# A change to a kernel

A Trainium2 kernel in raw Bass. Each change is traced through the code before it is run; then its result is given, and at the end why.

## The inputs

From the reference program:

~~~python
D_MODEL = 1024
BATCH = 1
SEQ = 256
DEPTH = 1
HEAD_DIM = 64
RWKV_HEADS = 8
RWKV_WIDTH = RWKV_HEADS * HEAD_DIM
ATT_HEADS = 8
ATT_WIDTH = ATT_HEADS * HEAD_DIM
IDX_HEADS = 8
IDX_DIM = 64
DECAY_RANK = 64
AAA_RANK = 64
GATE_RANK = 128
MAX_TOPK = 256
Q_BLOCK = 128
ROPE_THETA = 10000.0
D_FF = ((8 * D_MODEL // 3 + 255) // 256) * 256
NORM_EPS = 1e-6
LNX_EPS = 64e-5
RWKV_COLS = 3 * RWKV_WIDTH + DECAY_RANK + AAA_RANK + GATE_RANK
ATT_COLS = 3 * ATT_WIDTH
IDX_COLS = IDX_HEADS * IDX_DIM + IDX_DIM + IDX_HEADS
GATE_COLS = 2 * D_MODEL
IN_COLS = RWKV_COLS + ATT_COLS + IDX_COLS + GATE_COLS
GDN_HEADS = 8
GDN_DK = 128
GDN_DV = 128
GDN_CONV = 4
GDN_CHUNK = 64
DIL_PATTERN = ((128, 1), (512, 4), (2048, 16))
DIL_HEADS_PER_GROUP = 4
DIL_HD = 128
DIL_BLOCK = 128
N_EXPERTS = 64
TOP_K = 8
N_GROUPS = 8
TOPK_GROUPS = 4
D_EXPERT = 256
D_SHARED = 256
ROUTE_SCALE = 2.5
MOE_TOKEN_BLOCK = 512
EPS = 1e-6
GDN_QK_W = GDN_HEADS * GDN_DK
GDN_V_W = GDN_HEADS * GDN_DV
def setup_inputs(seed=0):
    out = dict(first_inputs(seed))
    for name, value in second_inputs(seed + 1).items():
        if name != "x":
            out[name + "_2"] = value
    return out
def setup_inputs(seed=0):
    import zlib
    import numpy as np
    out = dict(_drawn_inputs(seed))
    spreads = {}
    factors = {'k_k': 4.288,
     'lnx_b': 3.96,
     'g_mix_2': 2.706,
     'gdn_norm_g_2': 3.918,
     'dil_q_norm_g_2': 5.75,
     'dil_k_norm_g_2': 4.901}
    for name, (base, spread) in spreads.items():
        noise = np.random.default_rng([zlib.crc32(name.encode()), seed]).standard_normal(out[name].shape)
        drawn = base * np.exp(spread * noise) if base else spread * noise
        out[name] = __import__('jax').numpy.asarray(drawn.astype(out[name].dtype))
    for name, factor in factors.items():
        out[name] = (out[name] * factor).astype(out[name].dtype)
    return out
~~~

## The kernel

This version passes the check below. Parts that the changes do not touch are left out, as marked.

~~~python
from contextlib import ExitStack
import numpy as np
import concourse.bass as bass
from concourse import mybir
F32 = mybir.dt.float32
F32R = mybir.dt.float32r
ACT = mybir.ActivationFunctionType
ALU = mybir.AluOpType
AX = mybir.AxisListType
P = 128
D = 1024
S = 256
KD = D // P
TB = S // P
HEADS = 8
HD = 64
RW = HEADS * HD
RT = RW // P
DFF = 2816
# ... lines 20 to 28 left out
SLOTS = 6
SLOT = 2048
CH = 256
# ... lines 32 to 58 left out
def constants():
# ... lines 60 to 65 left out
    for level in range(6):
        half = 1 << level
        pair = (sh // (2 * half) == th // (2 * half)) & (sh // half % 2 == 0) & (th // half % 2 == 1)
# ... lines 69 to 75 left out
    parts.append(("before", np.tile((np.arange(8)[None, :] < np.arange(8)[:, None]).reshape(1, 64), (P, 1))))
# ... lines 77 to 82 left out
    at = 0
    for name, a in parts:
        CONST[name] = (at, a.shape[1])
        at += a.shape[1]
    return np.concatenate([a.astype(np.float32) for _, a in parts], 1)
GROUPS_OF_SIGNALS = {
# ... lines 89 to 98 stand in the diff
                      ("qk_var", 1), ("head_var", 1), ("variance_4", 1)],
    "dve_logs": [("soft_abs", 1), ("soft_one", 1), ("kd_log", 1)],
    "act_exps": [("rate_exp", 1), ("soft_exp", 1), ("soft_ln", 1), ("kd_ready", 1)],
# ... lines 102 to 138 left out
def build(nc, fp, out):
    ctx = ExitStack()
    with ctx:
        def sb(name, shape):
            return ctx.enter_context(nc.sbuf_tensor(name, shape, F32))
        def sb_two(name, shape):
# ... lines 145 to 147 left out
            return plain, ctx.enter_context(nc.sbuf_tensor(f"{name}_r", shape, F32R))
        sems = {}
        def sig(name):
            name = IN_GROUP.get(name, (name, 0))[0]
            if name not in sems:
                sems[name] = ctx.enter_context(nc.semaphore(name))
            return sems[name]
        def reached(name, n):
            return sig(name), n + IN_GROUP.get(name, (name, 0))[1]
        ncst = fp["consts"].shape[1]
        cst = sb("cst", [P, ncst])
        ring, ring_r = sb_two("ring", [P, SLOTS, SLOT])
        h, h_r = sb_two("h", [P, KD, S])
        u = sb("u", [P, KD, S])
        proj, proj_r = sb_two("proj", [P, 84, S])
        work, work_r = sb_two("work", [P, 10, 1024])
        vec = sb("vec", [P, VA + VB + VC])
        rs = sb("rs", [P, S])
        small = sb("small", [P, 256])
# ... lines 167 to 171 left out
        psum = ctx.enter_context(nc.psum_tensor("psum", [P, 8, 512], F32))
        bank = [psum[:, b, :] for b in range(8)]
        def const(name, rows=P):
            at, n = CONST[name]
            return cst[0:rows, at:at + n]
# ... lines 177 to 192 left out
        fill = [sig(f"slot_filled_{j}") for j in range(SLOTS)]
        multiplied = sig("chunks_multiplied")
        evacuated = sig("chunks_evacuated")
        class Stream:
            def __init__(self):
                self.n = self.linear = self.split = 0
            def skip(self, count, linear=True, split=False):
                self.n += count
                self.linear += count * linear
                self.split += count * split
        class Chunk:
            def __init__(self, place, c, j, it):
                self.c, self.j = c, j
                self.pair = c // 2 if it is None else it * (SLOTS // 2) + j // 2
                self.slot = (place.n + j) % SLOTS
                self.filled = ((place.n + j) // SLOTS + 1) * 16 + (0 if it is None else it * 16)
                self.n = c + place.n
                self.linear = c + place.linear
                self.parity = (place.linear + j) % 2
                self.split = c + place.split
                self.buffer = (place.split + j) % 2
                self.after = lambda: Chunk(place, c + 1, j + 1, it)
        def sweep(eng, place, count, body, linear=True, split=False):
            turns = count // SLOTS
            done = 0
            if turns > 1:
                with eng.Fori(0, turns) as it:
                    for j in range(SLOTS):
                        body(Chunk(place, it * SLOTS + j, j, it))
                done = turns * SLOTS
            for j in range(done, count):
# ... lines 224 to 230 stand in the diff
            def head(self, act, at):
                act.wait_ge(fill[at.slot], at.filled)
                if not isinstance(at.n, int) or at.n >= 2:
                    act.wait_ge(multiplied, at.n - 1)
                act.activation(self.heads[at.buffer], ring[:, at.slot, :], ACT.Copy).then_inc(hi_made, 1)
            def rest(self, dve, at):
                dve.wait_ge(hi_made, at.split + 1)
                dve.tensor_tensor(ring_r[:, at.slot, :], ring[:, at.slot, :], self.heads[at.buffer].bitcast(F32), ALU.subtract) \
                   .then_inc(lo_ready, 1)
            def act_input(self, act, q):
                for i in range(2):
                    act.wait_ge(*reached("u_ready", 2 * q + i + 1))
                    act.activation(self.xh[i], u[:, 4 * i:4 * i + 4, :], ACT.Copy).then_inc(sig("input_heads"), 1)
            def dve_input(self, dve, q):
                for i in range(2):
                    self.input_rest(dve, i, INPUTS_BEFORE[f"u{q}"] + i, u[:, 4 * i:4 * i + 4, :])
            def input_rest(self, dve, i, before, src):
                dve.wait_ge(*reached("input_heads", before + 1))
                dve.tensor_tensor(self.xl[i], src, self.xh[i].bitcast(F32), ALU.subtract).then_inc(sig("input_rests"), 1)
            def tiles(self, k):
                return self.xh[k // 4][:, k % 4, :], self.xl[k // 4][:, k % 4, :]
        def multiply_split(pe, sp_, at, products, halves=None):
            pe.wait_ge(hi_made, at.split + 1)
            for i, (o, (xh, xl), dst, start, stop) in enumerate(products):
                if halves and i % (len(products) // len(halves)) == 0:
                    pe.wait_ge(*reached("input_rests", halves[i * len(halves) // len(products)]))
                w = sp_.heads[at.buffer][:, o:o + P]
                pe.matmul(dst, w, xh, start=start, stop=False, skip_group_check=True)
                pe.matmul(dst, w, xl, start=False, stop=False, skip_group_check=True)
            pe.wait_ge(lo_ready, at.split + 1)
# ... lines 261 to 266 stand in the diff
        def halves_of(q):
            return INPUTS_BEFORE[f"u{q}"] + 1, INPUTS_BEFORE[f"u{q}"] + 2
        def rows_by(hid, first, end):
            return [(kt * D + m * P, hid[kt], bank[m // 2][:, m % 2 * S:(m % 2 + 1) * S], first and kt == 0 and m % 2 == 0, end and kt == 1)
                    for kt in range(2) for m in range(KD)]
        def columns(w, width, base=0):
            return lambda at: w[:, bass.ds(at.c * width + base, width)].rearrange("(k p) n -> p k n", p=P)
        def rows(w, tiles):
            return lambda at: w[bass.ds(at.c * (tiles * P), tiles * P), :].rearrange("(k p) n -> p k n", p=P)
        def columns_of_pair(w, base):
            return lambda at: w[:, bass.ds(at.pair * CH + base, CH)].rearrange("(k p) n -> p k n", p=P)
        def load(sp, place, count, source, linear=True):
            def body(at):
                if not isinstance(at.n, int) or at.n >= SLOTS:
                    sp.wait_ge(multiplied, at.n - (SLOTS - 1))
                src = source(at)
                sp.dma_start(ring[:, at.slot, :].rearrange("p (k n) -> p k n", k=src.shape[1]), src) \
                    .then_inc(fill[at.slot], 16)
            sweep(sp, place, count, body, linear)
        def pe_linear_split(pe, place, count, sp_, q):
            def body(at):
                pe.wait_ge(evacuated, at.linear + 1)
                multiply_split(pe, sp_, at, columns_by(sp_, bank[at.parity]), halves_of(q))
            sweep(pe, place, count, body, split=True)
        def evacuate(eng, place, count, write, split, end=True):
            def body(at):
                if not (end and isinstance(at.c, int) and at.c == count - 1):
                    split.head(eng, at.after())
                eng.wait_ge(multiplied, at.n + 1)
                write(at.c, bank[at.parity].rearrange("p (m t) -> p m t", t=S)).then_inc(evacuated, 1)
# ... lines 297 to 322 left out
        class FirstAside(Aside):
# ... lines 324 to 332 left out
            def modulate(self, pe, count):
                for _ in range(count):
# ... lines 335 to 341 left out
                    for c, at in chunks:
                        last = pe.matmul(mod_place(bank[6 if group == 1 else 7], c)[:, CH:2 * CH], c_act[:, k:k + 1], ring[:, at.slot, k * CH:(k + 1) * CH],
                                         start=(k == 0), stop=(k == KD - 1))
                        if k == KD - 1:
                            last.then_inc(multiplied, 1)
                    self.steps += 1
            def copy_modulation(self, act, groups):
                while self.copied < MOD_GROUPS[groups]:
                    c = self.copied
                    group = sum(c >= first for first in MOD_GROUPS) - 1
                    act.wait_ge(multiplied, self.chunk("mod", c).n + 1)
                    act.activation(mod_place(delta, c)[:, group, :], mod_place(bank[6 if group == 1 else 7], c)[:, CH:2 * CH], ACT.Copy).then_inc(sig("mod_copied"), 1)
                    self.copied += 1
            def multiply(self, pe, count):
                for _ in range(count):
# ... lines 357 to 359 left out
                    if i == 0:
                        pe.wait_ge(fill[at.slot], at.filled)
                        pe.wait_ge(evacuated, self.place.linear + c + 1)
                    last = pe.matmul(self.bank(c)[:, m * S:(m + 1) * S], ring[:, at.slot, k * CH + m * P:k * CH + (m + 1) * P],
                                     u[:, k, :], start=(k == 0), stop=(k == KD - 1))
                    if i == 2 * KD - 1:
                        last.then_inc(multiplied, 1)
                    self.done += 1
            def evacuate(self, act, until, write):
                while self.done < until:
                    c = self.done
                    act.wait_ge(multiplied, self.chunk("gate", c).n + 1)
                    write(c, self.bank(c).rearrange("p (m t) -> p m t", t=S)).then_inc(evacuated, 1)
                    self.done += 1
        over = sig("stage_over")
        class Stages:
            def __init__(self, eng):
                self.eng, self.n = eng, 0
            def end(self):
                self.n += 1
                self.eng.drain().then_inc(over, 1)
                self.eng.wait_ge(over, 4 * self.n)
# ... lines 382 to 384 left out
        squares = work[:, 0:2, :].rearrange("p a (k t) -> p (a k) t", t=S)
        def act_norm(act, r):
            act.activation(squares[:, 0:4, :], h[:, 0:4, :], ACT.Square).then_inc(sig(f"squares_act_{r}"), 1)
# ... lines 388 to 396 stand in the diff
        def dve_norm(dve, link, r, gain, shift=None, dst=u):
            dve.tensor_tensor(squares[:, 4:8, :], h[:, 4:8, :], h[:, 4:8, :], ALU.mult).then_inc(sig("squares_dve"), 1)
            dve.wait_ge(*reached(f"square_sum_{r}", 1))
            dve.tensor_scalar(rs[:, :], bank[7][:, 0:S], 1.0 / D, 1e-6, ALU.mult, ALU.add).then_inc(sig(f"variance_{r}"), 1)
            dve.wait_ge(*reached(f"root_{r}", 1))
            link(dve.reciprocal(rs[:, :], rs[:, :]))
            for half in (range(4), range(4, KD)):
                for k in half:
                    ins = dve.scalar_tensor_tensor(out=dst[:, k, :], in0=h[:, k, :], scalar=gain(k), in1=rs[:, :],
# ... lines 406 to 410 left out
                if dst is u:
                    ins.then_inc(sig("u_ready"), 1)
# ... lines 413 to 459 left out
        CONV_ASIDE = 10
        PROJ_2 = 16 + CONV_ASIDE
# ... lines 462 to 472 left out
        class BlockSolver:
# ... lines 474 to 478 left out
            def products(self, pe, dst, lhs, rhs):
# ... lines 480 to 558 left out
        def affine_y(act, c):
            act.wait_ge(*reached("y_turned", c + 1))
            for m in range(RT):
                act.activation(w4(2)[:, m, c * P:(c + 1) * P], bank[c][:, m * P:(m + 1) * P], ACT.Identity,
                               scale=v("lnx_g", m), bias=v("lnx_b", m)).then_inc(sig("y_affine"), 1)
# ... lines 564 to 588 left out
        def flat_of(ap):
            return ap.rearrange("p k t -> p (k t)")
# ... lines 591 to 685 left out
        def keys_of_pair(dve, i):
            pair = lambda src: src.rearrange("p (h c t) -> p h c t", h=2, c=TB)
            tiles = lambda base: proj[:, base + 2 * i:base + 2 * i + 2, :].rearrange("p h (c t) -> p h c t", c=TB)
# ... lines 689 to 718 left out
        def act_out(act, place, o, chunks, early=0, gates=False, finished=None):
# ... lines 720 to 726 left out
            for i, src in list(enumerate(o.pieces))[early:]:
                sp_, k = o.split_of(i)
# ... lines 729 to 747 left out
        def dve_out(dve, place, o, chunks, first_gated, write, early=0, gates=False, finished=None):
# ... lines 749 to 751 left out
            for i, src in list(enumerate(o.pieces))[early:]:
                sp_, k = o.split_of(i)
# ... lines 754 to 781 left out
        def pe_out(pe, place, o, first_tiles, chunks, finished=None):
            for c in range(chunks):
                at = Chunk(place, c, c, None)
                i = c - (chunks - 6)
                sp_ = o.first if i < 0 else o.second if i < 2 else o.mix
                halves = (o.before + 1, o.before + o.n - 1) if i < 0 else (o.before + o.n,) * 2 if i < 2 else (o.before + o.n + 1, o.before + o.n + 2)
                pe.wait_ge(evacuated, at.linear + 1)
                if first_tiles == 4 and i < 0 or 0 <= i < 2:
                    dst = lambda m: bank[2 * at.parity + m // 2][:, m % 2 * S:(m % 2 + 1) * S]
                    products = [(k * 4 * P + m * P, sp_.tiles(k), dst(m), m % 2 == 0 and k == 0, k == RT - 1)
                                for m in range(4) for k in range(RT)]
                else:
                    products = columns_by(sp_, bank[2 * at.parity])
# ... lines 795 to 809 left out
        def row_to_all(pe, dst, rows_, i, k, first=True):
# ... lines 811 to 828 left out
        score, rest = ([work[:, 2, i * S:i * S + P], extra[:, 4 + i, :]] for i in range(2))
# ... lines 830 to 846 left out
        mods = small[:, 128:176]
# ... lines 848 to 851 left out
        normf_squared, h_scale = small[:, 192:200], delta[:, 0, :]
        gain1, gain2, c_act = small[:, 176:184], small[:, 184:192], small[:, 192:200]
# ... lines 854 to 861 left out
        def pe_scores(pe, first, b, q_tile, key):
            for hd in range(HEADS):
                part = slice(HD * (hd % 2), HD * (hd % 2) + HD)
# ... lines 865 to 867 left out
        def tiles_of(t, at, n):
            return t.rearrange("p a (k t) -> p (a k) t", t=S)[:, at:at + n, :]
        split_in = Split([flat_of(proj_r[:, 46 + 8 * i:54 + 8 * i, :]) for i in range(2)],
                         [proj_r[:, 62 + 4 * i:66 + 4 * i, :] for i in range(2)], [proj_r[:, 70 + 4 * i:74 + 4 * i, :] for i in range(2)])
        split_free = Split([flat_of(proj_r[:, 8 * i:8 + 8 * i, :]) for i in range(2)],
# ... lines 873 to 878 stand in the diff
        out_1 = Out("out", split_free.heads, (of_tiles(16), of_tiles(20)), (of_tiles(54), of_tiles(58)), [y_rwkv, y_att], T_GATE + KD, 0)
        heads_2 = [flat_of(proj_r[:, t:t + 8, :]) for t in (0, 36)]
        out_2 = Out("out_2", heads_2, (of_tiles(8, 12), of_tiles(16, 20)), (of_tiles(44), of_tiles(64)),
                    [y_gdn[:, 0:4, :], y_gdn[:, 4:8, :], y_dil], T_GATE2 + KD, 2)
        out_2.mix = Split(heads_2, of_tiles(48, 52), of_tiles(56, 60))
        HID0 = 3 + DFF // CH
        def pool_split(pool, src, head, rest):
            by_128 = lambda ap: ap.rearrange("p (a t) -> p a t", t=P)
            pool.tensor_tensor(by_128(head), by_128(src), spread(const("ones"), 2 * S // P), ALU.mult)
            pool.drain()
            pool.tensor_tensor(rest, src, head.bitcast(F32), ALU.subtract).then_inc(sig("hid_split"), 1)
        @block.sync
        def _(sp):
# ... lines 892 to 933 left out
            sp.wait_ge(over, 4 * 4)
# ... lines 935 to 937 left out
            for first, count in ((0, 12), (12, 4)):
                load(sp, place, count, columns(fp["w_in_2"][0], CH, first * CH))
            for first, count in ((0, 18), (18, 8)):
                load(sp, place, count, columns(fp["w_in_2"][0], CH, DIL0 + first * CH))
# ... lines 942 to 948 stand in the diff
                return dst.rearrange("p (k n) -> p k n", k=k)
            sp.wait_ge(multiplied, place.n - 4)
            sp.dma_start(rows_of(shared_into[:, 0, :], KD), fp["w_sh_gate_2"][0].rearrange("(k p) n -> p k n", p=P)).then_inc(sig("shared_gate_loaded"), 16)
            sp.wait_ge(multiplied, place.n - 3)
# ... lines 953 to 959 stand in the diff
                    last, kind_before = at_place[at - 8]
                    if at == 8:
# ... lines 962 to 979 left out
        def _(pool):
# ... lines 981 to 1005 left out
            def between_masks(lv):
                if lv == 0:
                    for j in range(CHUNKS - 1):
                        pool.tensor_tensor(carry_mask[j], carry[:, :, j:j + 1].to_broadcast([P, RT, P]), spread(const("head_ones"), RT), ALU.mult) \
# ... lines 1010 to 1014 left out
            st.end()
            pool.drain().then_inc(sig("hid_split"), 3)
# ... lines 1017 to 1023 stand in the diff
                pool.wait_ge(*reached("g_state_ready", c))
                pool.tensor_tensor(g_decayed, g_state, chunk_decay[:, c - 1, :].rearrange("p (h o) -> p h o", o=1).to_broadcast([P, GH, P]), ALU.mult).then_inc(sig("g_state_decayed"), 1)
# ... lines 1026 to 1041 left out
        def _(act):
# ... lines 1043 to 1054 left out
            act.activation(w_idx, bank[5][:, 0:2 * HEADS].rearrange("p (b n) -> p b n", b=TB), ACT.Copy,
                           scale=float(HD) ** -0.5 * float(HEADS) ** -0.5).then_inc(sig("kidx_ready"), 1)
            for j, (_, tile) in enumerate(FIRST):
# ... lines 1058 to 1060 left out
                if j == 15:
                    act.wait_ge(*reached("kk_summed", 1))
                    act.activation(rs[:, :], bank[6][:, 0:S], ACT.Sqrt).then_inc(sig("kk_norm"), 1)
# ... lines 1064 to 1153 left out
            def exps(b):
                act.wait_ge(*reached("row_max", b + 1))
                for i in range(HEADS):
                    hd = head_at(i)
                    act.activation(logits[b][:, i, :], logits[b][:, i, :], ACT.Exp,
                                   bias=row_max[b][:, i:i + 1], accum_out=row_sum[b][:, hd:hd + 1]).then_inc(sig("probs_made"), 1)
# ... lines 1160 to 1186 left out
            def head_of_pair(i, at):
                act.wait_ge(evacuated, at.linear + 3)
                for k in (2 * i, 2 * i + 1):
                    ins = act.activation(split_free.tiles(k)[0], h[:, k, :], ACT.Copy, scale=v("norm2_g", k))
                ins.then_inc(sig("input_heads"), 1)
                act.activation(squares[:, 2 * i:2 * i + 2, :], h[:, 2 * i:2 * i + 2, :], ACT.Square).then_inc(sig("squares_act_1"), 1)
# ... lines 1193 to 1196 left out
            act.activation(rs[:, :], rs[:, :], ACT.Sqrt).then_inc(sig("root_1"), 1)
            split_free.head(act, Chunk(place, 2, 2, None))
            def silu_gate(pair, buffer):
                act.wait_ge(*reached("gate_steps", pair * 2 + 1))
                act.activation(ffn_tmp[buffer], ffn_tmp[buffer], ACT.Silu).then_inc(sig("gate_steps"), 1)
            def head_and_gate(at):
                split_free.head(act, at.after())
                if at.j % 2 == 0:
                    silu_gate(at.pair + 1, at.j // 2 % 3)
            silu_gate(0, 2)
            place.skip(2, False, True)
# ... lines 1208 to 1226 stand in the diff
                if c < QKV_2:
                    acc = w4(conv_units[c // 2])[:, 2 * (c % 2):2 * (c % 2) + 2, :]
                    for m in range(2):
                        act.activation(acc[:, m, :], src[:, m, :], ACT.Copy, scale=tap(3, 2 * c + m))
                    copy_to(0, ACT.Copy)(c, src).then_inc(evacuated, 1)
                elif c < 16:
# ... lines 1233 to 1245 stand in the diff
                    act.activation(soft_rows, soft_rows, ACT.Exp, scale=-1.0).then_inc(sig("soft_exp"), 1)
                if c == 7:
                    act.wait_ge(*reached("soft_one", 1))
                    act.activation(soft_rows, soft_rows, ACT.Ln).then_inc(sig("soft_ln"), 1)
                if c in range(4, 16, 2):
# ... lines 1251 to 1253 left out
                    if i < 4:
                        act.wait_ge(*reached("conv_done", i + 1))
                        act.activation(w4(conv_units[i]), proj[:, 4 * i:4 * i + 4, :], ACT.Square).then_inc(sig("qk_squared"), 1)
                if c == 13:
                    act.wait_ge(*reached("qk_var", 1))
                    act.activation(norm_rows, norm_rows, ACT.Sqrt).then_inc(sig("qk_root"), 1)
# ... lines 1260 to 1268 left out
            act.activation(eg.rearrange("p (b h) t -> p b (h t)", b=4), psum[:, 2:6, 0:384], ACT.Exp).then_inc(sig("eg_ready"), 1)
# ... lines 1270 to 1280 left out
            for c in range(CHUNKS):
# ... lines 1282 to 1284 left out
                act.activation(flat_pair(g_new[part]), psum[part, 2:4, :].rearrange("p b n -> p (b n)"), ACT.Copy).then_inc(sig("g_new_copied"), 1)
# ... lines 1286 to 1354 left out
            def out_heads_of(half):
# ... lines 1356 to 1358 left out
                act.activation(out_heads[part], psum[part, 6:8, :].rearrange("p b n -> p (b n)"), ACT.Copy,
                               scale=row_weight[half.odd][part, half.half:half.half + 1]).then_inc(sig("out_heads_made"), 1)
# ... lines 1361 to 1415 left out
        def _(dve):
# ... lines 1417 to 1510 left out
            tiles = lambda ap: ap.rearrange("p m (c t) -> p m c t", c=TB)
# ... lines 1512 to 1571 left out
            def rest_of_pair(i):
                dve.wait_ge(*reached("input_heads", INPUTS_BEFORE["ffn"] + i + 1))
                for k in (2 * i, 2 * i + 1):
                    head, rest = split_free.tiles(k)
                    ins = dve.scalar_tensor_tensor(out=rest, in0=h[:, k, :], scalar=v("norm2_g", k), in1=head.bitcast(F32), op0=ALU.mult, op1=ALU.subtract)
                ins.then_inc(sig("input_rests"), 1)
# ... lines 1578 to 1582 left out
            by_token = rs[:, :].rearrange("p (o t) -> p o t", o=1).to_broadcast([P, 2, S])
            def scale_gate(n, pair, buffer, src):
                dve.wait_ge(multiplied, n)
                dve.wait_ge(*reached("hid_split", pair + 1))
                dve.tensor_tensor(ffn_tmp[buffer], src.rearrange("p (m t) -> p m t", t=S), by_token, ALU.mult).then_inc(sig("gate_steps"), 1)
            def up_product(n, pair, buffer, src):
                dve.wait_ge(multiplied, n)
                dve.wait_ge(*reached("gate_steps", pair * 2 + 2))
                dst = ffn_tmp[buffer]
                dve.tensor_tensor(dst, dst, src.rearrange("p (m t) -> p m t", t=S), ALU.mult).then_inc(sig("pair_evacuated"), 1)
                dve.wait_ge(*reached("pair_evacuated", pair * 2 + 5))
                dve.tensor_tensor(dst, dst, by_token, ALU.mult).then_inc(sig("pair_evacuated"), 1)
# ... lines 1595 to 1597 left out
            dve.tensor_scalar(rs[:, :], bank[7][:, 0:S], 1.0 / D, 1e-6, ALU.mult, ALU.add).then_inc(sig("variance_1"), 1)
# ... lines 1599 to 1606 left out
            for first, end in ((0, 2), (2, 6), (6, 7)):
                q, cols = MOD_GROUPS[first + 1] - MOD_GROUPS[first], slice(2 * MOD_GROUPS[first], 2 * MOD_GROUPS[end])
                by_chunk = lambda ap: ap.rearrange("p (t q m) -> p t q m", q=q, m=2)
                turned = bank[6][:, 8 * first:8 * end].rearrange("p (t m q) -> p t q m", m=2, q=4)[:, :, 0:q, :]
                ins = dve.tensor_tensor(by_chunk(mods[:, cols]), turned, by_chunk(biases[:, cols]), ALU.add)
            link(ins)
            for gain, name, at in ((gain1, "g_mix_2", KD), (gain2, "g_ffn_2", 4 * KD)):
# ... lines 1614 to 1620 stand in the diff
                buffer = at.j // 2 % 3
                (up_product if at.j % 2 else scale_gate)(at.n + 1, at.pair + 1, buffer, bank[(buffer + 2) % 3 * 2 + at.j % 2])
# ... lines 1623 to 1653 stand in the diff
                if c == 14:
                    dve.wait_ge(*reached("root_3", 2))
                    link(dve.reciprocal(h_scale, h_scale))
                if c in (16, 17):
                    for k in range(4 * (c - 16), 4 * (c - 15)):
                        dve.scalar_tensor_tensor(out=h[:, k, :], in0=h[:, k, :], scalar=v("normf_g", k), in1=h_scale, op0=ALU.mult, op1=ALU.mult)
                if c == 4:
                    dve.wait_ge(*reached("ba_copied", 1))
# ... lines 1662 to 1669 left out
                if c == 9:
# ... lines 1671 to 1673 left out
                    dve.tensor_tensor_scan(gc_rows, const("within", GH), rate_rows, 0.0, ALU.mult, ALU.add).then_inc(sig("rates_summed"), 1)
                if c == 13:
                    dve.wait_ge(*reached("qk_row_sums", 1))
# ... lines 1677 to 1689 left out
                if c == 19:
                    dve.tensor_tensor(kd_col, bank[2][:, 320:336], small[:, 200:216], ALU.subtract).then_inc(sig("kd_log"), 1)
# ... lines 1692 to 1787 left out
            link(dve.tensor_copy(numbers, const("ones")))
            dve.tensor_tensor_scan(up_to, const("ones"), ident, 0.0, ALU.mult, ALU.add)
            link(dve.tensor_tensor_scan(numbers, const("ones"), const("ones"), 0.0, ALU.mult, ALU.add))
# ... lines 1791 to 1803 left out
            link(dve.tensor_tensor(same_e, same_e, const("before").rearrange("p (o g j) -> p o g j", o=1, g=GROUPS).to_broadcast([P, TB, GROUPS, GROUPS]), ALU.mult))
# ... lines 1805 to 1839 left out
            link(dve.tensor_tensor_scan(pad_row, const("ones", EXPERTS)[:, 0:EXPERTS], lack_row, 0.0, ALU.mult, ALU.max))
# ... lines 1841 to 1935 left out
        def _(pe):
# ... lines 1937 to 1946 left out
            stage = work[:, 2, :]
            for n, at, o in ((VA, 0, 0), (VB, P, VA), (VC, 2 * P, VA + VB)):
# ... lines 1949 to 1955 stand in the diff
                for k in range(KD):
                    last = pe.matmul(bank[4][64 * half:64 * half + 64, 0:S], idxw[:, k, 0:HD], u[:, k, :], start=(k == 0), stop=(k == KD - 1))
# ... lines 1958 to 1963 left out
            for j in range(len(FIRST)):
                at = Chunk(place, j, j, None)
                pe.wait_ge(evacuated, at.linear + 1)
# ... lines 1967 to 2019 left out
            def products(til, first, ch):
# ... lines 2021 to 2028 left out
            def of_values(dst, ch, kind, parts, first):
                for i in range(HEADS):
                    cols = slice(i % 4 * P + i // 4 * HD, i % 4 * P + i // 4 * HD + HD)
                    for be in parts:
                        part = slice(HD * be, HD * be + HD)
                        last = pe.matmul(dst[part, cols], prods_k[part, ch, i, kind, :], v_tok[part, ch, cols], start=(first and i == 0), stop=False,
                                         skip_group_check=True)
# ... lines 2036 to 2189 left out
            pe.wait_ge(evacuated, 2 + place.linear)
            place.skip(2, False, True)
            def gate_up(at):
                pe.wait_ge(*reached("pair_evacuated", at.pair * 2 + 4))
                multiply_split(pe, split_free, at, columns_by(split_free, bank[(at.j // 2 + 2) % 3 * 2 + at.j % 2]))
            sweep(pe, place, 2 * (DFF // CH) - 2, gate_up, linear=False, split=True)
            pe.wait_ge(*reached("pair_evacuated", 2 * (1 + DFF // CH)))
            def down(at):
# ... lines 2198 to 2212 stand in the diff
                    if i:
                        pe.wait_ge(*reached("spread_used", 4 * (i - 1) + (2 if kind == 0 else 4)))
                    for hh in range(2):
# ... lines 2216 to 2223 left out
                for hd in range(GH):
                    last = pe.transpose(bank[6 + hd // 4][:, hd % 4 * P:(hd % 4 + 1) * P], proj[:, T_GV + hd, c * P:(c + 1) * P], ident)
                last.then_inc(sig("gv_turned"), 1)
# ... lines 2227 to 2234 stand in the diff
                            last = pe.matmul(bank[4][32 * half:32 * half + GH, 0:S], baw[:, k, half * GH:half * GH + GH], u[:, k, :], start=(k == 0), stop=(k == KD - 1))
                    last.then_inc(sig("ba_multiplied"), 1)
                if c == 11:
                    pe.wait_ge(*reached("qk_squared", 4))
# ... lines 2239 to 2243 left out
                    last.then_inc(sig("qk_row_sums"), 1)
# ... lines 2245 to 2268 left out
            pe.wait_ge(evacuated, place.linear + 2)
# ... lines 2270 to 2294 left out
            for c in range(CHUNKS):
# ... lines 2296 to 2317 left out
                for hd in range(GH):
                    last = pe.matmul(out_of(hd), g_new[part, hd, :], g_prods[part, ch, hd, 1, :], start=(c == 0 and hd == 0), stop=(hd == GH - 1),
                                     skip_group_check=True)
# ... lines 2321 to 2381 left out
                        last = pe.transpose(bank[6][:, m * P:(m + 1) * P], d_tok[:, m * P:(m + 1) * P], ident)
                    last.then_inc(sig("d_turned"), 1)
            place.skip(8)
# ... lines 2385 to 2391 stand in the diff
            last.then_inc(sig("gain_spread"), 1)
            for b in range(TB):
                for k in range(KD):
                    last = pe.transpose(bank[2 * b + k // 4][:, k % 4 * P:(k % 4 + 1) * P], h[:, k, b * P:(b + 1) * P], ident)
            last.then_inc(sig("h_turned"), 1)
            pe.wait_ge(*reached("router_loaded", 32))
# ... lines 2398 to 2404 stand in the diff
                pe.wait_ge(*reached("shared_gate_loaded", 16))
                for piece in range(2):
# ... lines 2407 to 2434 left out
            pe.matmul(bank[7][:, EXPERTS:2 * EXPERTS], const("ones"), chosen_e[:, 0, :], start=False, stop=True).then_inc(sig("places_made"), 1)
# ... lines 2436 to 2513 left out
            def give_back(half, end=False):
                pe.wait_ge(*reached("out_rests_made", half.n + 1))
                rows_ = back[half.odd][half.part, half.half * S:(half.half + 1) * S]
                for b in range(TB):
                    for n in range(2):
                        for j, piece in enumerate((out_heads, out_rests)):
                            pe.matmul(bank[2 * b + n], rows_[:, b * P:(b + 1) * P], piece[half.part, n * 512:(n + 1) * 512], start=False, stop=(end and j == 1),
                                      skip_group_check=True)
            def fill(half, step):
# ... lines 2523 to 2572 left out
~~~

## The check

Each version is built for the chip and then run in the instruction-level simulator with its race detector on. The run must end, and the outputs must be finite and agree with the reference within bounds. A version can fail by a data race, a semaphore race, a deadlock, NaN or inf, wrong values, a read of memory that it has not written, or a refusal by the build. The simulator fills memory that was never written with NaN and refuses most reads of bytes that still belong to an earlier tile.

## Change 1, to the kernel above

~~~diff
--- before.py
+++ after.py
@@ -89,10 +89,10 @@
     "pe_turned": [("x_turned", 2), ("vectors_turned", 1), ("v_turned", 2), ("bk_turned", 4), ("att_v_turned", 2),
                   ("y_turned", 2), ("rows_turned", 1), ("gv_turned", 2), ("gk_turned", 2), ("d_v_turned", 2)],
     "pe_sums_of_squares": [("square_sum_0", 1), ("kk_summed", 1), ("square_sum_1", 1),
-                           ("square_sum_3", 1), ("qk_row_sums", 1), ("head_sums", 1),
+                           ("pair_out_made", 3), ("square_sum_3", 2), ("qk_row_sums", 1), ("head_sums", 1),
                            ("square_sum_4", 1)],
     "act_squares": [("squares_act_0", 1), ("kk_squared", 1), ("y_squared", 2), ("squares_act_1", 4),
-                    ("squares_act_3", 1), ("qk_squared", 4), ("head_squared", 8), ("squares_act_4", 1)],
+                    ("squares_act_3", 4), ("qk_squared", 4), ("head_squared", 8), ("squares_act_4", 1)],
     "act_roots": [("root_0", 1), ("kk_norm", 1), ("y_std", 2), ("root_1", 1), ("root_3", 2),
                   ("qk_root", 1), ("head_root", 1), ("root_4", 1)],
     "dve_variances": [("variance_0", 1), ("y_var", 2), ("variance_1", 1), ("variance_3", 2),
@@ -224,7 +224,7 @@
                 body(Chunk(place, j, j, None))
             place.skip(count, linear, split)
         hi_made, lo_ready = sig("heads_made"), sig("rests_made")
-        INPUTS_BEFORE = {"u0": 0, "out": 2, "ffn": 6, "u1": 10, "out_2": 12}
+        INPUTS_BEFORE = {"u0": 0, "out": 2, "ffn": 6, "u1": 10, "out_2": 14}
         class Split:
             def __init__(self, heads, xh, xl):
                 self.heads, self.xh, self.xl = heads, xh, xl
@@ -261,6 +261,15 @@
             for o, (xh, xl), dst, start, stop in products:
                 last = pe.matmul(dst, ring_r[:, at.slot, o:o + P], xh, start=False, stop=stop, skip_group_check=True)
             last.then_inc(multiplied, 1)
+        def heads_by(pe, sp_, at, products):
+            for o, (xh, xl), dst, start, stop in products:
+                w = sp_.heads[at.buffer][:, o:o + P]
+                pe.matmul(dst, w, xh, start=start, stop=False, skip_group_check=True)
+                pe.matmul(dst, w, xl, start=False, stop=False, skip_group_check=True)
+        def rests_by(pe, at, products):
+            for o, (xh, xl), dst, start, stop in products:
+                last = pe.matmul(dst, ring_r[:, at.slot, o:o + P], xh, start=False, stop=stop, skip_group_check=True)
+            return last
         def columns_by(sp_, dst):
             return [(k * CH + m * P, sp_.tiles(k), dst[:, m * S:(m + 1) * S], m == 0 and k == 0, k == KD - 1)
                     for k in range(KD) for m in range(2)]
@@ -388,9 +397,9 @@
             act.activation(small[:, 250:251], const("ones")[:, 0:1], ACT.Sqrt)
             act.wait_ge(*reached(f"variance_{r}", 1))
             act.activation(rs[:, :], rs[:, :], ACT.Sqrt).then_inc(sig(f"root_{r}"), 1)
-        def pe_norm(pe, r):
+        def pe_norm(pe, r, n):
             pe.wait_ge(*reached(f"squares_act_{r}", 1))
-            pe.wait_ge(*reached("squares_dve", r + 1))
+            pe.wait_ge(*reached("squares_dve", n))
             for k in range(KD):
                 last = pe.matmul(bank[7][:, 0:S], const("ones"), squares[:, k, :], start=(k == 0), stop=(k == KD - 1))
             last.then_inc(sig(f"square_sum_{r}"), 1)
@@ -873,6 +882,8 @@
                            [proj_r[:, 16 + 4 * i:20 + 4 * i, :] for i in range(2)], [proj_r[:, 24 + 4 * i:28 + 4 * i, :] for i in range(2)])
         split_in_2 = Split([flat_of(proj_r[:, 52 + 8 * i:60 + 8 * i, :]) for i in range(2)],
                            [proj_r[:, 68 + 4 * i:72 + 4 * i, :] for i in range(2)], [proj_r[:, 76 + 4 * i:80 + 4 * i, :] for i in range(2)])
+        split_first_2 = Split([flat_of(proj_r[:, 16:24, :])] * 2, split_in_2.xh, split_in_2.xl)
+        h_normed = tiles_of(work, 20, KD)
         ffn_tmp = [tiles_of(work, 16 + 2 * i, 2) for i in range(3)]
         ffn_h, ffn_l = proj_r[:, 32:32 + DFF // P, :], proj_r[:, 54:54 + DFF // P, :]
         mix_rests = of_tiles(74, 78)
@@ -942,7 +953,7 @@
             load(sp, place, 4, columns(fp["w_up_gdn_2"][0], CH))
             load(sp, place, 2, columns(fp["w_up_dil_2"][0], 512))
             load(sp, place, 4, columns(fp["w_out_2"][0], CH))
-            sp.wait_ge(over, 4 * 8)
+            sp.wait_ge(over, 4 * 7)
             sp.dma_start(router, fp["w_router_2"][0].rearrange("(k p) n -> p k n", p=P)).then_inc(sig("router_loaded"), 16)
             sp.dma_start(router_b, fp["router_bias_2"].to_broadcast([P, EXPERTS])).then_inc(sig("router_loaded"), 16)
             def rows_of(dst, k):
@@ -953,7 +964,7 @@
             sp.dma_start(rows_of(shared_into[:, 1, :], KD), fp["w_sh_up_2"][0].rearrange("(k p) n -> p k n", p=P)).then_inc(sig("shared_up_loaded"), 16)
             sp.wait_ge(multiplied, place.n - 2)
             sp.dma_start(rows_of(shared_into[:, 2, :], 2), fp["w_sh_down_2"][0].rearrange("(k p) n -> p k n", p=P)).then_inc(sig("shared_down_loaded"), 16)
-            sp.wait_ge(over, 4 * 10)
+            sp.wait_ge(over, 4 * 9)
             half_d = KD // 2 * DE
             for at, e, kind in piece_order:
                 if at - 8 in at_place:
@@ -1017,7 +1028,6 @@
             for i in range(DFF // CH):
                 pool.wait_ge(*reached("pair_evacuated", 2 * (i + 3)))
                 pool_split(pool, *(flat_of(ap) for ap in (ffn_tmp[(i + 2) % 3], ffn_h[:, 2 * i:2 * i + 2, :], ffn_l[:, 2 * i:2 * i + 2, :])))
-            st.end()
             st.end()
             g_solver.pool(pool, lambda lv: None)
             for c in range(1, CHUNKS - 1):
@@ -1208,19 +1218,29 @@
             sweep(act, place, 2 * (DFF // CH) - 2, head_and_gate, linear=False, split=True)
             sweep(act, place, DFF // (2 * P) - 1, lambda at: split_free.head(act, at.after()), linear=False, split=True)
             place.skip(1, False, True)
-            st.end()
-            act.wait_ge(*reached("h_added", 1))
-            act.activation(squares[:, 0:4, :], h[:, 0:4, :], ACT.Square).then_inc(sig("squares_act_3"), 1)
-            split_in_2.head(act, Chunk(place, 0, 0, None))
-            act.activation(small[:, 250:251], const("ones")[:, 0:1], ACT.Sqrt)
-            for n, variance in enumerate((rs[:, :], h_scale)):
-                act.wait_ge(*reached("variance_3", n + 1))
-                act.activation(variance, variance, ACT.Sqrt).then_inc(sig("root_3"), 1)
-            split_in_2.act_input(act, 1)
+            first, second = (Chunk(place, j, j, None) for j in range(2))
+            act.wait_ge(fill[first.slot], first.filled)
+            act.activation(split_first_2.heads[0], ring[:, first.slot, :], ACT.Copy).then_inc(hi_made, 1)
+            for i in range(4):
+                act.wait_ge(*reached("h_added", i + 1))
+                act.activation(squares[:, 2 * i:2 * i + 2, :], h[:, 2 * i:2 * i + 2, :], ACT.Square).then_inc(sig("squares_act_3"), 1)
+                if i == 2:
+                    act.activation(small[:, 250:251], const("ones")[:, 0:1], ACT.Sqrt)
+            split_in_2.head(act, second)
+            act.wait_ge(*reached("variance_3", 1))
+            act.activation(rs[:, :], rs[:, :], ACT.Sqrt).then_inc(sig("root_3"), 1)
+            for i in range(4):
+                act.wait_ge(*reached("u_ready", 2 + i + 1))
+                for dst in (lambda k: u[:, k, :], lambda k: split_in_2.tiles(k)[0]):
+                    for k in (2 * i, 2 * i + 1):
+                        ins = act.activation(dst(k), h_normed[:, k, :], ACT.Identity, scale=gain1[:, k:k + 1], bias=mods[:, k:k + 1])
+                ins.then_inc(sig("input_heads"), 1)
+            act.wait_ge(*reached("variance_3", 2))
+            act.activation(h_scale, h_scale, ACT.Sqrt).then_inc(sig("root_3"), 1)
             copy_to = lambda base, func: lambda c, src: act.activation(proj[:, bass.ds(c * 2 + base, 2), :], src, func)
             for c in range(PROJ_2):
                 at = Chunk(place, c, c, None)
-                if c + 1 < PROJ_2:
+                if 1 <= c < PROJ_2 - 1:
                     split_in_2.head(act, at.after())
                 act.wait_ge(multiplied, at.n + 1)
                 src = bank[at.parity].rearrange("p (m t) -> p m t", t=S)
@@ -1233,13 +1253,14 @@
                     copy_to(0, ACT.Silu)(c, src).then_inc(evacuated, 1)
                 else:
                     copy_to(T_DQ, ACT.Copy)(c - 16, src).then_inc(evacuated, 1)
-                if c == 1:
+                if c == 2:
                     act.wait_ge(*reached("ba_multiplied", 1))
                     act.activation(beta_rows, bank[4][0:GH, 0:S], ACT.Copy)
                     act.activation(rate_rows, bank[4][32:32 + GH, 0:S], ACT.Copy).then_inc(sig("ba_copied"), 1)
                 if c == 3:
                     act.wait_ge(*reached("rates_loaded", 32))
                     act.activation(rate_col, rate_col, ACT.Exp).then_inc(sig("rate_exp"), 1)
+                    act.wait_ge(*reached("ba_copied", 1))
                     act.activation(beta_rows, beta_rows, ACT.Sigmoid).then_inc(sig("beta_ready"), 1)
                 if c == 5:
                     act.wait_ge(*reached("soft_abs", 1))
@@ -1614,7 +1635,8 @@
                 link(dve.tensor_scalar(gain, mods[:, at:at + KD], 1.0, None, ALU.add))
                 link(dve.tensor_tensor(gain, gain, vec[:, VROWS[name][0]:VROWS[name][0] + KD], ALU.mult))
             normf = vec[:, VROWS["normf_g"][0]:VROWS["normf_g"][0] + KD]
-            dve.tensor_tensor(normf_squared, normf, normf, ALU.mult)
+            link(dve.tensor_tensor(normf_squared, normf, normf, ALU.mult))
+            dve.tensor_scalar(normf_squared, normf_squared, 1e-6, None, ALU.add)
             link(dve.tensor_tensor(gain1, gain1, normf, ALU.mult))
             def rest_and_pair(at):
                 split_free.rest(dve, at.after())
@@ -1623,31 +1645,35 @@
             sweep(dve, place, 2 * (DFF // CH) - 2, rest_and_pair, linear=False, split=True)
             sweep(dve, place, DFF // (2 * P) - 1, lambda at: split_free.rest(dve, at.after()), linear=False, split=True)
             place.skip(1, False, True)
-            dve.wait_ge(multiplied, place.n)
-            st.end()
-            for half in range(2):
-                at = slice(4 * half, 4 * half + 4)
-                dve.tensor_tensor(h[:, at, :], h[:, at, :], psum[:, 2 * half:2 * half + 2, :].rearrange("p b (m t) -> p (b m) t", t=S), ALU.add) \
-                   .then_inc(sig("h_added"), 1)
-            dve.wait_ge(*reached("h_added", 2))
-            dve.tensor_tensor(squares[:, 4:8, :], h[:, 4:8, :], h[:, 4:8, :], ALU.mult).then_inc(sig("squares_dve"), 3)
-            split_in_2.rest(dve, Chunk(place, 0, 0, None))
+            first, second = (Chunk(place, j, j, None) for j in range(2))
+            split_first_2.rest(dve, first)
+            for i in range(4):
+                if i < 3:
+                    dve.wait_ge(*reached("pair_out_made", i + 1))
+                else:
+                    dve.wait_ge(multiplied, place.n)
+                at = slice(2 * i, 2 * i + 2)
+                dve.tensor_tensor(h[:, at, :], h[:, at, :], bank[i].rearrange("p (m t) -> p m t", t=S), ALU.add).then_inc(sig("h_added"), 1)
             dve.wait_ge(*reached("square_sum_3", 1))
-            link(dve.tensor_scalar(rs[:, :], bank[7][:, 0:S], 1e-6 / D, 1e-12, ALU.mult, ALU.add))
-            dve.scalar_tensor_tensor(out=rs[:, :], in0=bank[6][:, 0:S], scalar=1.0 / D, in1=rs[:, :], op0=ALU.mult, op1=ALU.add).then_inc(sig("variance_3"), 1)
-            dve.tensor_scalar(h_scale, bank[7][:, 0:S], 1.0 / D, 1e-6, ALU.mult, ALU.add).then_inc(sig("variance_3"), 1)
+            dve.tensor_scalar(rs[:, :], bank[6][:, 0:S], 1.0 / D, 1e-12, ALU.mult, ALU.add).then_inc(sig("variance_3"), 1)
             dve.wait_ge(*reached("root_3", 1))
             link(dve.reciprocal(rs[:, :], rs[:, :]))
-            for half in (range(4), range(4, KD)):
-                for k in half:
-                    ins = dve.scalar_tensor_tensor(out=u[:, k, :], in0=h[:, k, :], scalar=gain1[:, k:k + 1], in1=rs[:, :], op0=ALU.mult, op1=ALU.mult)
-                link(ins)
-                for k in half:
-                    ins = dve.tensor_scalar(u[:, k, :], u[:, k, :], mods[:, k:k + 1], None, ALU.add)
-                ins.then_inc(sig("u_ready"), 1)
-            split_in_2.dve_input(dve, 1)
+            def normed_pair(i):
+                at = slice(2 * i, 2 * i + 2)
+                dve.tensor_tensor(h_normed[:, at, :], h[:, at, :], by_token, ALU.mult).then_inc(sig("u_ready"), 1)
+            normed_pair(0)
+            for i in range(4):
+                if i < 3:
+                    normed_pair(i + 1)
+                dve.wait_ge(*reached("input_heads", INPUTS_BEFORE["u1"] + i + 1))
+                part = slice(2 * i % 4, 2 * i % 4 + 2)
+                dve.tensor_tensor(split_in_2.xl[i // 2][:, part, :], u[:, 2 * i:2 * i + 2, :], split_in_2.xh[i // 2][:, part, :].bitcast(F32), ALU.subtract) \
+                   .then_inc(sig("input_rests"), 1)
+            dve.wait_ge(*reached("square_sum_3", 2))
+            dve.tensor_scalar(h_scale, bank[7][:, 0:S], 1.0 / D, 1e-6, ALU.mult, ALU.add).then_inc(sig("variance_3"), 1)
+            split_in_2.rest(dve, second)
             for c in range(PROJ_2):
-                if c:
+                if c > 1:
                     split_in_2.rest(dve, Chunk(place, c, c, None))
                 if 2 <= c < 2 + QKV_2:
                     conv_chunk(dve, Chunk(place, c - 2, c - 2, None))
@@ -1949,7 +1975,7 @@
                 last = pe.transpose(bank[4][:, o:o + n], stage[0:n, at:at + P], ident[0:n, 0:n])
             last.then_inc(sig("vectors_turned"), 1)
             st.end()
-            pe_norm(pe, 0)
+            pe_norm(pe, 0, 1)
             pe.wait_ge(*reached("u_ready", 2 * 1))
             pe.wait_ge(*reached("idxw_loaded", 16))
             for half in range(2):
@@ -2198,15 +2224,30 @@
                 pe.wait_ge(*reached("hid_split", at.c + 4))
                 hid = [(ffn_h[:, 2 * at.c + kt, :], ffn_l[:, 2 * at.c + kt, :]) for kt in range(2)]
                 multiply_split(pe, split_free, at, rows_by(hid, at.c == 0, at.c == DFF // (2 * P) - 1))
-            sweep(pe, place, DFF // (2 * P), down, linear=False, split=True)
-            st.end()
+            sweep(pe, place, DFF // (2 * P) - 1, down, linear=False, split=True)
+            at = Chunk(place, 0, 0, None)
+            last_of_hid = DFF // P - 2
+            hid = [(ffn_h[:, last_of_hid + kt, :], ffn_l[:, last_of_hid + kt, :]) for kt in range(2)]
+            pe.wait_ge(*reached("hid_split", 3 + DFF // CH))
+            pe.wait_ge(hi_made, at.split + 1)
+            pe.wait_ge(lo_ready, at.split + 1)
+            products = rows_by(hid, False, True)
+            for i in range(4):
+                pair = [products[kt * KD + m] for kt in range(2) for m in (2 * i, 2 * i + 1)]
+                heads_by(pe, split_free, at, pair)
+                last = rests_by(pe, at, pair)
+                if i < 3:
+                    last.then_inc(sig("pair_out_made"), 1)
+                else:
+                    last.then_inc(multiplied, 1)
+            place.skip(1, False, True)
+            for i in range(4):
+                pe.wait_ge(*reached("squares_act_3", i + 1))
+                for k in (2 * i, 2 * i + 1):
+                    last = pe.matmul(bank[6][:, 0:S], normf_squared[:, k:k + 1].to_broadcast([P, P]), squares[:, k, :], start=(k == 0), stop=(k == KD - 1))
+            last.then_inc(sig("square_sum_3"), 1)
             for k in range(KD):
-                if k == 0:
-                    pe.wait_ge(*reached("squares_act_3", 1))
-                if k == 4:
-                    pe.wait_ge(*reached("squares_dve", 2 + 2))
-                pe.matmul(bank[7][:, 0:S], const("ones"), squares[:, k, :], start=(k == 0), stop=(k == KD - 1))
-                last = pe.matmul(bank[6][:, 0:S], normf_squared[:, k:k + 1].to_broadcast([P, P]), squares[:, k, :], start=(k == 0), stop=(k == KD - 1))
+                last = pe.matmul(bank[7][:, 0:S], const("ones"), squares[:, k, :], start=(k == 0), stop=(k == KD - 1))
             last.then_inc(sig("square_sum_3"), 1)
             def spread_pair(i):
                 for kind in range(3):
@@ -2227,8 +2268,18 @@
             for c in range(PROJ_2):
                 at = Chunk(place, c, c, None)
                 pe.wait_ge(evacuated, at.linear + 1)
-                multiply_split(pe, split_in_2, at, columns_by(split_in_2, bank[at.parity]), halves_of(1) if c == 0 else None)
+                products = columns_by(split_in_2, bank[at.parity])
                 if c == 0:
+                    pe.wait_ge(hi_made, at.split + 1)
+                    pe.wait_ge(lo_ready, at.split + 1)
+                    for i in range(4):
+                        pe.wait_ge(*reached("input_rests", INPUTS_BEFORE["u1"] + i + 1))
+                        heads_by(pe, split_first_2, at, products[4 * i:4 * i + 4])
+                        last = rests_by(pe, at, products[4 * i:4 * i + 4])
+                    last.then_inc(multiplied, 1)
+                else:
+                    multiply_split(pe, split_in_2, at, products)
+                if c == 1:
                     pe.wait_ge(*reached("ba_loaded", 16))
                     for k in range(KD):
                         for half in range(2):
@@ -2385,7 +2436,7 @@
             st.end()
             pe_out(pe, place, out_2, 2, 10)
             st.end()
-            pe_norm(pe, 4)
+            pe_norm(pe, 4, 2)
             for k in range(KD):
                 last = pe.matmul(bank[5 + k // 4][:, k % 4 * P:(k % 4 + 1) * P], mods[:, 5 * KD + k:5 * KD + k + 1].to_broadcast([P, P]), ident,
                                  start=True, stop=True)
@@ -2398,7 +2449,7 @@
             pe.wait_ge(*reached("variance_4", 1))
             for k in range(KD):
                 if k % 4 == 0:
-                    pe.wait_ge(*reached("u_ready", 2 * 3 - 1 + k // 4))
+                    pe.wait_ge(*reached("u_ready", 7 + k // 4))
                 last = pe.matmul(bank[7][0:EXPERTS, 0:S], router[:, k, :], u[:, k, :], start=(k == 0), stop=(k == KD - 1))
             last.then_inc(sig("routed"), 1)
             def shared_products():
~~~

### Trace

1. The diff, hunk by hunk.
 - Signal groups: `pair_out_made` (3) enters `pe_sums_of_squares`; `square_sum_3` goes 1 to 2; `squares_act_3` goes 1 to 4.
 - `INPUTS_BEFORE["out_2"]` goes 12 to 14.
 - New `heads_by`, `rests_by`; `pe_norm` takes `n`.
 - `split_first_2` (heads in proj 16:24) and `h_normed` (work tiles 20 to 27) are added.
 - sync: `over` thresholds 4*8 to 4*7 and 4*10 to 4*9; pool loses one `st.end()`.
 - ACT, DVE, PE: one stage end is removed, and the residual add, norm 3, input split and first chunk become pairwise. `ba` moves from c == 0 to c == 1, its copy from c == 1 to c == 2.
 - `normf_squared` gains 1e-6. `u_ready` for the router becomes 7 + k // 4.

2. Stage counts. One `st.end()` leaves act, dve, pe and pool; `end` waits `4 * self.n`, so four engines stay in step. The sync thresholds after the removed stage fall by one; the earlier `over, 4 * 4` stays. Sync lines 942 onward load the router and experts, both later. Were there other `over` waits in the left-out lines? Sync's left-out lines before the `w_in_2` loads are 892 to 933 and 935 to 937; those stages precede the removed one.

3. Group counts. `pe_sums_of_squares` order: square_sum_0, kk_summed, square_sum_1, pair_out_made x3, square_sum_3 x2, qk_row_sums. PE issues three `pair_out_made` in `down`'s tail, then two `square_sum_3`, then `qk_row_sums` at c == 11. The order agrees. `act_squares`: four `squares_act_3` after `squares_act_1` (4), then `qk_squared`. Agrees.

4. `squares_dve`. Formerly norm 0 gave 1, norm 3 gave +3 and norm 4 waited `r + 1` = 5, so the total was 1 + 3 + 1. Now norm 3 gives none, so norm 4 reaches 2, and `pe_norm(pe, 4, 2)` waits for 2. Norm 1 uses ACT squares only.

5. `u_ready`. Norm 0 gives 2; new norm 3 gives 4 (`normed_pair`), so the total is 6; norm 4 gives 7 and 8. The router waits 7 + k // 4: 7 at k = 0, 8 at k = 4. ACT waits 2 + i + 1 = 3..6. Agrees. `input_heads`: u0 2, out 4, ffn 4, u1 now 4, so out_2 begins at 14. ACT increments once per pair and `input_rests` likewise. Agrees.

6. Heads and buffers. The first chunk's parity: `split` at `place`. PROJ_2 chunk 0 uses `split_first_2.heads[0]`, and both entries are the same region, so `at.buffer` does not matter there. proj 16:24 was split_free's `xh[0]`, `xh[1]` (16:24), read by gate/up matmuls. When is it overwritten? ACT writes it after the `down` heads: the last `split_free.head(act, at.after())` in the down sweep waits `multiplied >= at.n - 1` for the down chunk it heads, and all gate/up chunks precede. For the last down chunk n = N, `head` waits for `multiplied` N - 1, which means chunks through N - 2 have finished. Down has DFF // 256 = 11 chunks, so gate/up finished. DVE's `rest_of_pair` readers of these heads came before the products. The write is closed.

7. Ring for chunk 0. ACT waits `fill`. DVE `split_first_2.rest(dve, first)` waits `hi_made, split + 1`, then writes `ring_r[:, slot]`. The hi_made order is on ACT in order: first is `split + 1`, second `split + 2`. `split_in_2.head(act, second)` waits `multiplied, at.n - 1` with at.n = N + 2 (N the last down chunk, zero based; first is N + 1), so N + 1: all down chunks but the last, N, are counted when the value is N + 1. `multiplied` counts chunks 0..N as N + 1, so it includes the last down chunk. The second head writes split_in_2.heads buffer, proj 52:60 or 60:68, which overlaps `ffn_l` 54:76. The last down chunk must have read `ffn_l` by then: it has.

8. Is `xh`/`xl` of split_in_2 (68:76, 76:84) clear? ACT writes 68.. after `u_ready`, after all down products. ffn_l spans 54:76, read before `multiplied`; ACT waited on that in step 7. `xl` by DVE follows `multiplied, place.n`. Which place.n? DVE `place.skip(1)` precedes, so place.n counts all down chunks. Closed.

9. `hid_split` on PE: the sweep waits `at.c + 4`, with c from 0; last c = 10 gives 14. The new wait is 3 + 11 = 14. Same value. The sweep of 10 uses turns = 1, so `done` = 0 and static Chunks are used; formerly 11 was also unrolled. The sweep's `end` flag `at.c == DFF // (2 * P) - 1` is never true inside now; the tail passes `rows_by(hid, False, True)`. `products[kt * KD + m]`; start False; stop at kt == 1. Pair i's columns m = 2i, 2i+1 are bank i, matching DVE's `bank[i]`. In `heads_by` the `o` values are kt * D + m * P, right.

10. PSUM bank contention in the residual: DVE reads bank i while PE writes bank i + 1; different banks. Norm then uses banks 6, 7. Who used them before? Gate/up used banks (0..2)*2 + parity, 0 to 5. `bank[6]` was read by DVE for mods early and by ACT `copy_modulation` before; these precede the down sweep through DVE's later `lo_ready` increments, which PE waits for, and through the stage ends. bank[7] held square_sum_1, read before `gate_steps`. Then chunk 0 writes `bank[at.parity]`, bank 0 or 1, after `evacuated, at.linear + 1`. Does this wait order it after DVE's residual read of bank 0 or 1? Down is linear=False, so `evacuated` says nothing. But PE waits on `squares_act_3` 4, which follows `h_added` 4, so all bank reads are over. Chunk 1 follows in order.

11. `squares`: work tiles 0 to 7. ACT writes after h_added i + 1; readers of norm 1 finished. `ffn_tmp` is work tiles 16 to 21, and `h_normed` tiles 20 to 27 overlaps ffn_tmp[2] (20, 21). ffn_tmp is read by Pool's `pool_split`, whose last increments feed `hid_split` 14, waited by PE before the last chunk, and DVE waits `multiplied`. Pool's head read precedes its final increment on the same instruction chain with a drain. Closed. What else lives in tiles 22 to 27? `work` w4 uses conv_units of four tiles: w4(n) may be written by ACT at c < QKV_2. ACT writes `acc` `w4(conv_units[0])` at c = 0, after `multiplied` for chunk 0, which needs input_rests 4, which follows ACT's reads of all `h_normed`. Closed.

12. Semaphore values on `h_added`: four increments, ACT waits 1..4. DVE's own reads of h in `normed_pair` come after `square_sum_3`, which needs squares of all four pairs, hence `h_added` 4. Closed. `rs`: the DVE write of `rs` follows `square_sum_3` 1; earlier rs readers are DVE's own by_token ops; their last outputs were `pair_evacuated` and Pool waited on them, so they are complete. `link` covers reciprocal to `normed_pair`, as its use elsewhere does, e.g. before gain products; its body is left out.

13. Variance arithmetic. Old: rs = sum6/D + (sum7 * 1e-6/D + 1e-12). New: normf_squared + 1e-6 weights the squares, giving sum6/D + 1e-12. Equal. `normf_squared` shares `small[:, 192:200]` with `c_act`. The in-place add is preceded by `link`; the add itself is unlinked, but the next `link(gain1)` or later waits precede PE's read. Does PE's read have an order? PE waits squares_act_3, via h_added from DVE, and many DVE completions after it, in order. The next instruction `link(dve.tensor_tensor(gain1...))` completes after it on a strict FIFO. Closed.

14. `h_scale` = delta[:, 0, :]: written by DVE after `square_sum_3` 2, ACT root after variance_3 2. ACT `root_3` 2 is after the u1 heads; DVE waits root_3 2 only at c == 14. Deadlock check: ACT waits `variance_3` 2 after its heads; DVE gives it after four rests, which need `input_heads` 4. No cycle. DVE's `normed_pair(i + 1)` precedes waits. PE's `square_sum_3` 2 is issued before chunk 0. No cycle.

15. `ba`: PE at c == 1 writes bank[4] from `u`. u is written by ACT with bias `mods`, and its completion is shown by `input_heads`, whose increment sits on the last of four ACT instructions; DVE then bumps `input_rests`, PE waits 4 values. u is ready. Bank 4's last earlier readers: gate/up evacuation, all before. ACT copies at c == 2 after `ba_multiplied`; PE's signal comes after chunk 1's matmuls and needs nothing from ACT's c == 2. DVE waits `ba_copied` at c == 4. ACT at c == 3 now waits `ba_copied` before Sigmoid. `ba_loaded` still precedes.

16. proj 16:24 as heads of chunk 0 versus writes of proj. ACT `copy_to(0)` at chunk c writes proj 2c, 2c + 1; c = 8 writes 16, long after chunk 0. DVE conv only reads the same tiles. Pool or g_solver in proj 16:24? Those follow. What about split_in_2 heads for c = 2, buffer equal to chunk 0's parity? It waits `multiplied`, and region 52:60 or 60:68 was unused by chunk 0. The ACT loop head for c = 1 gives c = 2's head; the c = 0 iteration skips, since `second` was done. DVE's `c > 1` matches.

17. `split_in_2.rest(dve, second)` comes after the h_scale wait; the chunk-1 PE wait `lo_ready` follows chunk 0. `lo_ready` order on DVE: first, second, then c = 2. Fine. The ring slot of `first` gets filled by sync's linear wait on `multiplied`, unaffected. DVE's tail `rest(first)` is before `pair_out_made`; ACT gives hi_made for it before any h_added wait. No cycle.

18. The removed stage end also ordered Pool and spread lines. Pool goes from `pool_split` to its later `st.end()` and then g_solver, still gated. PE's `spread_pair` from line 2212 on writes banks and waits `spread_used`; its consumers and bank use are partly left out. The sync `rates_loaded`, `ba_loaded` loads stand on lines left out; whether one relied on the removed stage is not printed, yet their `over` thresholds would have had to change in the diff if they counted past it.

19. Forecast. Every count and traced order closes. The riskiest new access is chunk 0's heads in proj 16:24 over split_free's inputs, closed by the `multiplied, at.n - 1` wait in the preceding down head. What remains is unseen use of work tiles 22 to 27 and of proj 16:24 near this place. A pass is forecast.

Verdict before the run: it passes the check (chance of passing: 70 in 100).

### Result

The version passed the check. It also gave the right result on a Trainium2 chip.

## Why change 1 passed

A near version failed with a data race:

~~~text
RaceCondition: Single-core race (core 0)
READ(work) without proper synchronization with prior op WRITE(work) which is Activation instruction #278, but this READ is only synchronized with Activation instructions through #274.
Prior Instruction I-4174 : ACT Activation wait:S[pe_milestones]>=8 out=[dt.float32@work_set+4096:[[10240, 8], [1, 256]]] in=[dt.float32@psum_set+2048:[[4096, 8], [1, 256]], 0, 1, 0] func=ActivationFunctionType.Copy 
Current Instruction I-4185 : ACT Activation out=[dt.float32@work_set+4096:[[10240, 8], [1, 256]]] in=[dt.float32@work_set+4096:[[10240, 8], [1, 256]], 0, 1, 0] func=ActivationFunctionType.Sigmoid  update:S[beta_ready]++1
~~~

From that version to this one:

~~~diff
--- before.py
+++ after.py
@@ -1261,4 +1261,5 @@
                     act.wait_ge(*reached("rates_loaded", 32))
                     act.activation(rate_col, rate_col, ACT.Exp).then_inc(sig("rate_exp"), 1)
+                    act.wait_ge(*reached("ba_copied", 1))
                     act.activation(beta_rows, beta_rows, ACT.Sigmoid).then_inc(sig("beta_ready"), 1)
                 if c == 5:
~~~

The `beta_rows` work is the sharpest break point. Its copy moves from `if c == 1` to `if c == 2`, while the in-place Sigmoid stays at `c == 3`, on the same engine.

Before the change no explicit wait was needed. At `c == 2` ACT issues `split_in_2.head(act, at.after())` for chunk 3, after the copy. PE waits for that head on `hi_made`, and ACT at `c == 3` waits `multiplied` for chunk 3, so the copy is covered.

After the move the copy is issued behind that head. The `multiplied` wait then covers ACT only through the head. In the near version's message the numbers fit: #274 is likely the head of chunk 3, then come two `acc` activations and the `copy_to`, and #278 is the copy to work+4096. The message names the pair: write I-4174 (Copy) and read I-4185 (Sigmoid).

The line `act.wait_ge(*reached("ba_copied", 1))` closes it. `ba_copied` is raised by the `rate_rows` copy issued just after the `beta_rows` copy. The rule is the detector's, as its message states: a same-engine read needs synchronization with the prior write, and program order is not enough. The near version on a chip: not run.

The trace in hindsight. Step 7 says that at the value N + 1 all down chunks but the last are counted, which is false; its next sentence corrects it, and its conclusion holds. Step 15 decided the real risk: it quotes the new wait ("now waits `ba_copied` before Sigmoid") but gives no reason, not asking what ordered copy and Sigmoid before the move. Step 19 instead names "chunk 0's heads in proj 16:24" as riskiest, so the outcome was right with the decisive hazard only touched. Step 18 rested on left-out lines and a guess about `rates_loaded` timing, and step 11 on the unprinted `conv_units`. The pass settles, for the simulator run, the doubts about work tiles 22 to 27, proj 16:24 and the loads.

To carry over. When a copy moves one loop turn later while its same-engine reader stays, recompute which earlier instruction each wait before the reader covers, here the head of chunk 3. If the write is now issued behind it, the detector needs a wait or an explicit drain between the two, such as the wait on `ba_copied`.
